# A change to a kernel

A Trainium2 kernel in raw Bass. Each change is traced through the code before it is run; then its result is given, and at the end why.

## The inputs

From the reference program:

~~~python
D_MODEL = 1024
BATCH = 1
SEQ = 1024
DEPTH = 2
DEC_BATCH = 1
DEC_SEQ = 64
PAST_LEN = 256
CHUNK = 64
HEAD_DIM = 64
D_MIX = D_MODEL
RMS_EPS = 1e-6
NEG_INF = -1e30
N_EVEN = (DEPTH + 1) // 2
N_ODD = DEPTH // 2
H_A = (D_MIX // 2) // HEAD_DIM
KVH_A = 2
G_A = H_A // KVH_A
WINDOW = 128
A_LEFT = WINDOW // CHUNK
A_KEEP = min(WINDOW, PAST_LEN)
T5_BUCKETS = 32
T5_MAX_DIST = 128
C_B = D_MIX // 2
H_B = C_B // HEAD_DIM
DECAY_LORA = 64
ICLR_LORA = 64
VRES_LORA = 32
GATE_LORA = 128
LNX_EPS = 64e-5
B_SPLITS = (C_B, DECAY_LORA, C_B, C_B, ICLR_LORA, GATE_LORA)
B_PROJ = sum(B_SPLITS)
H_C = (D_MIX // 2) // HEAD_DIM
C_LEFT = 8
C_KEEP = min(C_LEFT * CHUNK, PAST_LEN)
REL_CLIP = 128
C_D = D_MIX // 2
CONV_W = 31
LN_EPS = 1e-5
D_FF = -(-8 * D_MODEL // (3 * 256)) * 256
E_SPLITS = (H_A * HEAD_DIM, KVH_A * HEAD_DIM, KVH_A * HEAD_DIM, B_PROJ)
O_SPLITS = (H_C * HEAD_DIM, H_C * HEAD_DIM, H_C * HEAD_DIM, 2 * C_D)
E_IN = sum(E_SPLITS)
O_IN = sum(O_SPLITS)
~~~

The reference program's inputs, by name, type and shape:

~~~text
x_prompt: float32 [1, 1024, 1024]
x_sample: float32 [1, 64, 1024]
cache_a_k: float32 [1, 1, 128, 2, 64]
cache_a_v: float32 [1, 1, 128, 2, 64]
state_b_wkv: float32 [1, 1, 8, 64, 64]
state_b_shift: float32 [1, 1, 1792]
cache_c_k: float32 [1, 1, 256, 8, 64]
cache_c_v: float32 [1, 1, 256, 8, 64]
state_d_conv: float32 [1, 1, 30, 512]
norm_mix_g: float32 [2, 1024]
norm_ffn_g: float32 [2, 1024]
norm_final_g: float32 [1024]
t5_table: float32 [32, 8]
w_in_e: float32 [1, 1024, 2560]
w_out_e: float32 [1, 1024, 1024]
a_sink: float32 [1, 8]
b_mu: float32 [1, 1792]
b_w0: float32 [1, 512]
b_w2: float32 [1, 64, 512]
b_a0: float32 [1, 512]
b_a2: float32 [1, 64, 512]
b_g2: float32 [1, 128, 512]
b_kk: float32 [1, 512]
b_ka: float32 [1, 512]
b_rk: float32 [1, 8, 64]
b_lnx_w: float32 [1, 512]
b_lnx_b: float32 [1, 512]
b_v0: float32 [0, 512]
b_v1: float32 [0, 512, 32]
b_v2: float32 [0, 32, 512]
w_in_o: float32 [1, 1024, 2560]
w_out_o: float32 [1, 1024, 1024]
c_rel_table: float32 [1, 8, 257]
d_dw_w: float32 [1, 31, 512]
d_dw_b: float32 [1, 512]
d_ln_g: float32 [1, 512]
d_ln_b: float32 [1, 512]
ffn_w_gate: float32 [2, 1024, 2816]
ffn_w_up: float32 [2, 1024, 2816]
ffn_w_down: float32 [2, 2816, 1024]
~~~

## The kernel

This version passes the check below. Parts that the changes do not touch are left out, as marked.

~~~python
from contextlib import ExitStack
import numpy as np
import concourse.bass as bass
from concourse import mybir
F32 = mybir.dt.float32
F32R = mybir.dt.float32r
ACT = mybir.ActivationFunctionType
ALU = mybir.AluOpType
AX = mybir.AxisListType.X
ds = bass.ds
P = 128
D = 1024
KT = D // P
SEQ = 1024
DEC = 64
NT = SEQ + DEC
CHUNK = 64
HD = 64
PAIRS = 4
# ... lines 20 to 26 left out
PBW = 1 + SEQ + 1 + DEC
W1 = PBW - 1
G3 = W1 // 3
WP = W1 - DEC + P
BLOCKS = 9
WAVE = 3
SLOTS = 3
TURN_LAG, VALUE_LAG = 2, 3
# ... lines 35 to 40 left out
LN_EPS = 1e-5
# ... lines 42 to 44 left out
UW = 2 * (TAPS - 1) + NT
# ... lines 46 to 54 left out
class Chain:
# ... lines 56 to 65 left out
    def loop(self, start, end, per, body):
# ... lines 67 to 70 left out
        first = self.n
# ... lines 72 to 74 left out
        assert self.n - first == per, (self.n - first, per)
        self.extra = 0
        self.n = first + per * (end - start)
def trunk(nc, d):
    ctx = ExitStack()
    with ctx:
        def at(name, shape, offset, dt=F32):
            return nc.alloc_sbuf_tensor_at(name, shape, dt, offset=offset, align_bytes=4)
        def sem(name):
            return ctx.enter_context(nc.semaphore(name))
        tok = 4 * NT
        H0 = 16512
        TMP0 = H0 + 2 * KT * tok
        tmp_bytes = 2 * tok + 4 * 384 * (3 + 2 + 2)
        BIG0 = TMP0 + tmp_bytes
        big_bytes = 12 * tok + 4 * 4 * UW + 4 * tok
        WR0 = BIG0 + big_bytes
        CO0 = WR0 + 6 * 4 * D
        h_hi = at("h_hi", [P, KT, NT], H0, F32R)
        h_lo = at("h_lo", [P, KT, NT], H0 + KT * tok, F32R)
        sumsq = at("sumsq", [P, NT], TMP0)
        rstd = at("rstd", [P, NT], TMP0 + tok)
        o = TMP0 + 2 * tok
        gate_t = at("gate_t", [P, NG, 384], o)
        up_t = at("up_t", [P, 2, 384], o + 4608)
        hid_t = at("hid_t", [P, 2, 384], o + 7680)
        shift_t = at("shift_t", [P, 2, W1], o)
        sq_t = gate_t
        x = at("x", [P, KT, NT], BIG0)
        hid0 = BIG0 + 8 * 4 * PBW
        hid_hi = at("hid_hi", [P, HID, NT], hid0, F32R)
        hid_lo = at("hid_lo", [P, HID, NT], hid0 + HID * tok, F32R)
        pb = at("pb", [P, NPB, PBW], BIG0)
        akvq = at("akvq", [P, 6, NT], BIG0 + NPB * 4 * PBW)
        cproj = at("cproj", [P, 12, NT], BIG0)
        u_buf = at("u_buf", [P, 4, UW], BIG0 + 12 * tok)
        z_buf = at("z_buf", [P, 4, NT], BIG0 + 12 * tok + 16 * UW)
        w_raw = [at(f"w_raw{s}", [P, KT, P], WR0 + s * 4 * D) for s in range(2)]
        w_hi = [at(f"w_hi{s}", [P, KT, P], WR0 + (2 + s) * 4 * D, F32R) for s in range(2)]
        w_lo = [at(f"w_lo{s}", [P, KT, P], WR0 + (4 + s) * 4 * D, F32R) for s in range(2)]
        cursor = [CO0]
# ... lines 116 to 118 left out
        def const(name, shape):
            size = 4 * int(np.prod(shape[1:]))
            if cursor[0] < keep_out[1] and cursor[0] + size > keep_out[0]:
                cursor[0] = keep_out[1]
            t = at(name, shape, cursor[0])
            cursor[0] += size
            return t
        ident = const("ident", [P, P])
        flip = const("flip", [P, P])
        ones = const("ones", [P, P])
# ... lines 129 to 137 left out
        rw_par = const("rw_par", [P, PAIRS, 9])
        rw_eps = const("rw_eps", [P, 2])
        conv_par = const("conv_par", [P, 4, TAPS + 3])
        sink = const("sink", [P, 8])
        zc0 = cursor[0]
        zc = at("zc", [P, ZW], zc0)
        vec_sb = const("vec_sb", [P, VEC_A + VEC_C])
        assert cursor[0] <= nc.sbuf_usable_end, (cursor[0], nc.sbuf_usable_end)
        cursor[0] = H0
        wa2 = at("wa2", [P, PAIRS * P], TMP0)
        g2 = at("g2", [P, PAIRS * P], TMP0 + 4 * PAIRS * P)
        keep_out[:] = [TMP0, TMP0 + 8 * PAIRS * P]
# ... lines 150 to 153 left out
        spare0 = cursor[0]
# ... lines 155 to 157 left out
        spare_end = cursor[0]
        sa0 = cursor[0]
        sa = [const("sa0", [P, 2, WAVE, 6, CHUNK])]
        bt_level = const("bt_level", [P, LEVELS - 1, 2 * WAVE, CHUNK])
        y_mid = at("y_mid", [P, W1], sa0)
        y_var = at("y_var", [P, W1], sa0 + 4 * W1)
# ... lines 164 to 166 left out
        akv = [const("akv0", [P, 2, WAVE, HD]), at("akv1", [P, 2, WAVE, HD], zc0)]
        sa += [at("sa1", [P, 2, WAVE, 6, CHUNK], spare0)]
        tm1 = spare0 + 4 * 2 * WAVE * 6 * CHUNK
        tm += [[at(f"tm1{b}", [P, 4, P], tm1 + 16 * P * b if b < 2 else zc0 + 24 * HD) for b in range(WAVE)]]
        assert tm1 + 2 * 16 * P <= spare_end and 6 * HD + 4 * P <= VEC_A + VEC_C
        wz = const("wz", [P, 2, WAVE, 2, HD])
        r_eff = const("r_eff", [P, WAVE, 2, CHUNK])
        m_all = const("m_all", [P, 2 * WAVE, HD])
        m_diag0 = cursor[0]
        m_diag = const("m_diag", [P, 2 * WAVE, HD])
        h_all = const("h_all", [P, 2 * WAVE, HD])
        s_all = const("s_all", [P, 2 * WAVE + 1, HD])
        bk_hat = const("bk_hat", [P, 2, WAVE * P])
        decay_end = const("decay_end", [P, 2 * BLOCKS])
        centre = const("centre", [P, P])
        state_in = const("state_in", [P, PAIRS, HD])
        state_out = const("state_out", [P, 2, PAIRS, HD])
        assert cursor[0] <= BIG0 , (cursor[0], BIG0)
        keep_out[:] = [0, 0]
        def attention_memory(tag, nb, heads, cache_blocks, v_width, heads_k, pt_blocks, vt_slots):
            cursor[0] = H0
            cols = nb * P + heads
# ... lines 189 to 195 stand in the diff
            return m
        mem_a = attention_memory("a", 2, 1, 1, P, 1, 4, 1)
        mem_c = attention_memory("c", 5, 0, 2, 4 * P, 4, 10, 2)
        bias_first = at("c_bias_first", [P, 2, 5 * P], o)
        bias_first_a = at("a_bias_first", [P, 2, 2 * P + 1], m_diag0)
        ln_t = const("ln_t", [P, 4, NT])
        ln_r = const("ln_r", [P, NT])
        assert cursor[0] <= BIG0, (cursor[0], BIG0)
        cursor[0] = hid0
        pick_a = const("pick_a", [P, VEC_A])
        pick_c = const("pick_c", [P, 3, VEC_C])
        table_a = const("table_a", [P, 8])
        table_c = const("table_c", [P, 3, 8])
        sq_first = const("sq_first", [P, KT, NT])
        assert cursor[0] <= WR0, (cursor[0], WR0)
        PS = ctx.enter_context(nc.psum_tensor("PS", [P, 8, 512], F32))
        x_home = nc.dram_tensor("x_home", (P, KT, NT), F32, kind="Internal").ap()
        vec_rows = [nc.dram_tensor(f"vec_rows{i}", (8, P, n), F32, kind="Internal") for i, n in enumerate((VEC_A, VEC_C))]
        names = """first_sums first_squares gains_loaded consts_loaded w_loaded0 w_loaded1 w_hi_ready w_lo_ready product_done evac_done
            h_hi_ready h_lo_ready sq_done sum_done stat_done stat_read ms_ready rstd_ready gate_ready
            u_ready hid_ready hid_hi_ready hid_lo_ready dve_chain barrier stored x_saved y_ready
            vec_done vec_copied vec_stored
            rw_loaded low_mixed squashed low_done sg_ready cum_ready exp_ready ksq_ready
            kks_ready ss_done log_ready root_ready affine_ready ymid_ready rk_ready bonus_done hat_ready tm_done tm_ready ab_done sa_ready
            x_init bt_ready y_done ysb_ready xprod_done xadd akv_done akv_ready wz_done wz_ready reff_done
            r_ready mh_done mdiag_ready hbd_ready mbd_ready s_init s_done s_new yb_done y_stored mean_done
# ... lines 222 to 228 stand in the diff
        x_loaded = [sem(f"x_loaded{g}") for g in range(NG)]
        stages = [("w_e", 20, KT, 0), ("w_oe", 8, KT, 0)]
        for k0, kn in FFN_GROUPS:
            stages += [("w_gu0", 2 * kn, KT, 2 * k0), ("w_d0", 8, kn, k0)]
        stages += [("w_o", 20, KT, 0), ("w_oo", 8, KT, 0)]
# ... lines 234 to 239 left out
        S_IN = [0, 2 + 2 * len(FFN_GROUPS)]
        def stage_groups(layer):
            first = S_IN[layer] + 2
            return [(first + 2 * i, first + 2 * i + 1, k0, kn) for i, (k0, kn) in enumerate(FFN_GROUPS)]
# ... lines 244 to 248 left out
        def pe_tile(pe, n, slot, kn, hi, lo, before=None):
# ... lines 250 to 264 left out
        def pe_stage(pe, s, hi, lo, before=None, norm=None):
# ... lines 266 to 278 left out
        def pe_first(pe):
# ... lines 280 to 289 left out
            for bank, c0, cn in ((6, 0, 512), (7, 512, VEC_C - 512)):
                if bank == 7:
                    pe.wait_ge(sm["vec_copied"], 1)
                for k in range(3):
                    last = pe.matmul(PS[0:8, bank, 0:cn], table_c[:, k, :], pick_c[:, k, c0:c0 + cn],
# ... lines 295 to 298 left out
        def pe_stats(pe, norm):
            for g, (c0, cn) in enumerate(GROUPS):
# ... lines 301 to 307 left out
                pe.matmul(PS[:, 6 + n % 2, 0:cn], ones[:, :], (sumsq if norm else rstd)[:, c0:c0 + cn],
# ... lines 309 to 315 left out
        def sp_tile(sp, s, slot, i):
            name, _, kn, first = stages[s]
# ... lines 318 to 320 left out
            src = d[name][i + first, :, :, :] if not name.startswith("w_d") else d[name][i, :, first:first + kn, :]
            sp.dma_start(w_raw[slot][:, 0:kn, :], src).then_inc(w_loaded[slot], 16)
# ... lines 323 to 331 left out
        def act_hi(act, j, slot, base, kn):
# ... lines 333 to 335 left out
            act.activation(w_hi[slot][:, 0:kn, :], w_raw[slot][:, 0:kn, :], ACT.Copy).then_inc(sm["w_hi_ready"], 1)
        def act_stage(act, s, work=None, begun=False, turn=None):
# ... lines 338 to 346 left out
            for slot in range(2):
# ... lines 348 to 350 left out
                if slot and turn:
                    turn()
                if n < n_tiles:
                    act_hi(act, 0, slot, bases[s + 1], tiles_k[n])
        def act_turn(act, norm, h, s):
            def turn():
# ... lines 357 to 359 left out
            return turn
# ... lines 361 to 386 left out
        def act_h(act, norm, h, order):
            for i, g in order:
                c0, cn = GROUPS[g]
                wait_x(act, norm, i, g)
                act.activation(h_hi[:, ds(i, 1), c0:c0 + cn], x[:, ds(i, 1), c0:c0 + cn], ACT.Copy,
                               scale=gains[:, norm, ds(i, 1)]).then_inc(sm["h_hi_ready"], 1)
        def dve_h(dve, norm, h, order, first):
            for n, (i, g) in enumerate(order):
                c0, cn = GROUPS[g]
                dve.wait_ge(sm["h_hi_ready"], first + (n + 1))
# ... lines 397 to 598 left out
        def dve_residual(dve, s, after=None, turn=None):
# ... lines 600 to 631 left out
        def dve_concat(dve, layer, first):
            for n, (i, g) in enumerate(by_group):
                dve.wait_ge(sm["h_hi_ready"], first + n + 1)
# ... lines 635 to 659 left out
        def act_squash(act):
            def work(j, slot):
                if isinstance(j, int) and j == stages[0][1] // 2 - 1 and slot:
                    act.wait_ge(sm["low_mixed"], 1)
                    act.activation(pb[0:HD, 12, 1:PBW], pb[0:HD, 12, 1:PBW], ACT.Tanh).then_inc(sm["squashed"], 1)
                    act.activation(pb[:, 13, 1:PBW], pb[:, 13, 1:PBW], ACT.Sigmoid).then_inc(sm["squashed"], 1)
            return work
        def rwkv_act(act):
# ... lines 668 to 688 left out
            def rate_gate(p):
# ... lines 690 to 692 left out
                bank = 0 if p else 3
# ... lines 694 to 712 left out
            def main(p, f):
                if p is not None:
                    act.wait_ge(sm["log_ready"], 2 * p if p else 1)
                    act.activation(kk_[:, 0:W1], kk_[:, 0:W1], ACT.Exp, scale=-0.5).then_inc(sm["root_ready"], 1)
                    act.wait_ge(sm["cum_ready"], p + 1)
                    act.activation(pinv[:, 0:W1], kt_[:, 0:W1], ACT.Exp, scale=DECAY).then_inc(sm["exp_ready"], 1)
# ... lines 719 to 723 left out
                if p is not None:
                    act.activation(at_rt[:, 1, 0:W1], kt_[:, 0:W1], ACT.Exp, scale=-DECAY).then_inc(sm["exp_ready"], 1)
                if f is not None:
# ... lines 727 to 729 left out
                    act.wait_ge(sm["log_ready"], 2 * f + 3 if p is not None else 2 * PAIRS)
                    act.activation(y_var[:, :], y_var[:, :], ACT.Exp, scale=-0.5).then_inc(sm["vroot_ready"], 1)
            def phase(m, back, front):
# ... lines 733 to 744 left out
                if front is not None:
                    for blk in range(WAVE):
                        act.wait_ge(sm["tm_done"], 3 * qf + (blk + 1))
                        act.activation(tm[front % 2][blk][:, :, :], PS[:, TM_BANKS[blk], :].rearrange("p (a b) -> p a b", a=4),
                                       ACT.Copy).then_inc(sm["tm_ready"], 1)
# ... lines 750 to 752 left out
                if back is not None:
                    act.wait_ge(sm["mh_done"], qb + 1)
                    act.activation(h_all[:, :, :].rearrange("p (b a) c -> p b a c", a=2),
                                   PS[:, 4:6, WAVE * HD:2 * WAVE * HD].rearrange("p a (b c) -> p b a c", c=HD),
                                   ACT.Copy).then_inc(sm["hbd_ready"], 1)
# ... lines 758 to 765 left out
                act.activation(akv[front % 2][:, :, :, :].rearrange("p h b c -> p (h b c)"), PS[:, 1, 0:6 * HD],
                               ACT.Copy).then_inc(sm["akv_ready"], 1)
                for l in range(LEVELS - 1):
                    for h in range(2):
                        act.wait_ge(sm["y_done"], 10 * qf + (2 * l + h + 1))
                        act.activation(y_sb[:, h, :, :].rearrange("p b c -> p (b c)"),
                                       PS[:, 2 * h, 0:WAVE * CHUNK], ACT.Copy).then_inc(sm["ysb_ready"], 1)
# ... lines 773 to 775 left out
        def rwkv_pool(pool):
            pool.wait_ge(sm["gated"], 1)
            for m in range(PAIRS):
                for w in range(3):
# ... lines 780 to 783 left out
                    pool.tensor_tensor(m_diag[:, :, :], eye[:, :].unsqueeze(1).broadcast_to([P, 2 * WAVE, CHUNK]),
                                       decay_end[:, 2 * WAVE * w:2 * WAVE * (w + 1)].unsqueeze(2)
                                       .broadcast_to([P, 2 * WAVE, CHUNK]), ALU.mult).then_inc(sm["mdiag_ready"], 1)
        def rwkv_pe(pe):
# ... lines 788 to 794 left out
            def decay_low(p):
                spread(wa2[0:HD, p * P:(p + 1) * P], halves[0], low, 0).then_inc(sm["low_done"], 1)
            def rate_low(p):
                if p:
                    pe.wait_ge(sm["sg_ready"], 2 * p + 1)
                spread(wa2[HD:P, p * P:(p + 1) * P], halves[1], low, 0 if p else 3).then_inc(sm["low_done"], 1)
# ... lines 801 to 836 left out
            values = pb[:, :, :].rearrange("p a c -> p (a c)")
            def intra(w, b):
                bank = 2 if b % 2 == 0 else 0
# ... lines 840 to 1011 left out
        def rwkv_dve(dve, chain):
# ... lines 1013 to 1025 left out
            def scan(p, first, count):
                if first == 0:
                    dve.wait_ge(sm["sg_ready"], 2 * p + 1)
                for c in range(first, min(first + count, NC)):
                    c0 = c * CHUNK if c < SEQ // CHUNK else W1 - DEC
                    scanned[p] = chain.step(dve.tensor_tensor_scan(kt_[:, c0:c0 + CHUNK], ones[:, 0:CHUNK],
# ... lines 1032 to 1034 left out
            def main(p, f):
                if p is not None:
                    n = chain.step(dve.memset(kt_[:, SEQ:W1 - DEC], 0.0))
# ... lines 1038 to 1056 left out
                    dve.tensor_copy(decay_end[:, 0:nq].unsqueeze(2),
# ... lines 1058 to 1078 left out
            def hats(w):
                for blk, n, c0 in wave_runs(w):
                    ends = decay_end[:, 2 * (WAVE * w + blk):2 * (WAVE * w + blk + n)]
                    for i, src in enumerate((bt_, kt_)):
                        ins = dve.tensor_tensor(
                            bk_hat[:, i, blk * P:(blk + n) * P].rearrange("p (a c) -> p a c", c=CHUNK),
                            src[:, c0:c0 + n * P].rearrange("p (a c) -> p a c", c=CHUNK),
                            ends.unsqueeze(2).broadcast_to([P, 2 * n, CHUNK]), ALU.mult)
                ins.then_inc(sm["hat_ready"], 1)
            def phase(m, back, front):
# ... lines 1089 to 1091 left out
                def read_intra(b):
                    bank = 2 if b % 2 == 0 else 0
                    dve.wait_ge(sm["ab_done"], 3 * qf + (b + 1))
                    dve.tensor_tensor(s[:, :, b, :, :].rearrange("p h a c -> p h (a c)"),
                                      PS[:, bank:bank + 2, 0:6 * CHUNK],
                                      sa_mask[:, :, :].rearrange("p a c -> p (a c)").unsqueeze(1)
                                      .broadcast_to([P, 2, 6 * CHUNK]), ALU.mult).then_inc(sm["sa_ready"], 1)
                def bt_mask(l):
                    dve.tensor_tensor(bt_level[:, l, :, :], s[:, :, :, 5, :].rearrange("p h b c -> p (h b) c"),
                                      level_mask[:, l:l + 1, :].broadcast_to([P, 2 * WAVE, CHUNK]), ALU.mult)\
                        .then_inc(sm["bt_ready"], 1)
                def new_state(c):
                    dve.wait_ge(sm["s_done"], 17 * m + (6 * back + c + 1))
                    to = 2 * WAVE if back == 2 and c == 3 else c + 1
                    dve.tensor_tensor(s_all[:, to, :], PS[:, 4, 0:HD], h_all[:, c, :], ALU.add)\
# ... lines 1107 to 1134 left out
                if front is not None:
# ... lines 1136 to 1139 left out
                    eyes = eye[:, :].unsqueeze(1).broadcast_to([P, WAVE, CHUNK])
# ... lines 1141 to 1144 left out
                if back is not None:
# ... lines 1146 to 1148 left out
                    dve.tensor_tensor(m_all[:, :, :].rearrange("p (b a) c -> p b a c", a=2),
                                      PS[:, 4:6, 0:WAVE * HD].rearrange("p a (b c) -> p b a c", c=HD),
                                      m_diag[:, :, :].rearrange("p (b a) c -> p b a c", a=2), ALU.add)\
                       .then_inc(sm["mbd_ready"], 1)
                if front is None:
                    for c in range(steps):
                        new_state(c)
                        if m + 1 < PAIRS:
                            scan(m + 1, 3 * c, 3)
                    if m + 1 < PAIRS:
# ... lines 1159 to 1186 left out
        STEPS = PAIRS * BLOCKS
        QN = NT // 4
        MEAN_STEP, VAR_STEP, ROOT_STEP = 18, 27, 31
        def shape_of(cfg, b):
            if b < BLOCKS - 1:
                n = min(b + 1, cfg["nb"])
                return P, n, 0, n * P
            return DEC, 0, cfg["cache"], cfg["cache"] * P + DEC
        def key_blocks(cfg, b):
            rows, own, cached, width = shape_of(cfg, b)
            if own:
                return [(h, i, P) for h in range(2) for i in range(own)]
            return [(h, i, P) for h in range(2) for i in range(cached)] + [(h, cached, DEC) for h in range(2)]
        def turns_through(cfg, n):
            return sum((len(key_blocks(cfg, i % BLOCKS)) + 3) // 4 for i in range(n))
        def each_step(*parts):
            for t in range(STEPS + max(lag for _, lag in parts)):
                for part, lag in parts:
                    if 0 <= t - lag < STEPS:
                        part(t - lag)
        def att_pe(pe, cfg):
            mem, nb, se = cfg["mem"], cfg["nb"], cfg["sems"]
            if cfg["sink"]:
                for bank in range(4):
                    pe.matmul(PS[:, bank, nb * P:nb * P + 1], ident[:, :], x0_mask[:, 0:1], start=True, stop=True)
            def scores(n):
                m, b = divmod(n, BLOCKS)
                rows, own, cached, width = shape_of(cfg, b)
                if b == BLOCKS - 1 and m == 0:
                    pe.wait_ge(sm["cache_loaded"], cfg["caches"])
                if cfg["norm"]:
# ... lines 1218 to 1223 stand in the diff
                else:
                    parts = [(lambda h, c0, cn: cfg["k_cache"](m)[halves[h], c0:c0 + cn], 0, cached * P),
                             (lambda h, c0, cn: cfg["keys"](m)[halves[h], SEQ + c0:SEQ + c0 + cn], cached * P, DEC)]
                for src, to, count in parts:
                    for c0 in range(0, count, 512):
                        cn = min(512, count - c0)
                        for h in range(2):
                            col = cfg["score_bank"](n, h) * 512 + to + c0
# ... lines 1232 to 1237 stand in the diff
                                                (ln_t, VAR_STEP, sm["lnv_done"], sm["lnq_ready"])):
# ... lines 1239 to 1268 stand in the diff
                blocks = key_blocks(cfg, b)
                k = turns_through(cfg, n)
# ... lines 1271 to 1282 stand in the diff
                m, b = divmod(n, BLOCKS)
# ... lines 1284 to 1290 stand in the diff
                vt = mem["vt"][:, m % cfg["vt_slots"], :, :]
                for i in range(count):
                    for h in range(2):
                        at_block = [j for j, (bh, bi, _) in enumerate(blocks) if (bh, bi) == (h, i)][0]
                        keys = blocks[at_block][2]
                        if own:
                            v = vt[:, b + 1 - own + i, halves[h]]
                        elif i < cached:
                            v = cfg["v_cache"](m)[:, i, halves[h]]
                        else:
# ... lines 1301 to 1308 stand in the diff
            def exps(n):
                m, b = divmod(n, BLOCKS)
                rows, own, _, width = shape_of(cfg, b)
                first, end = cfg["soft_cols"](own, width)
                i = n % SLOTS
                for h in range(2):
                    act.wait_ge(se["max_ready"], 2 * n + h + 1)
                    act.activation(mem["s"][0:rows, i, h, first:end], mem["s"][0:rows, i, h, first:end], ACT.Exp,
                                   scale=-1.0, bias=st[0:rows, i, 0, h:h + 1], accum_out=st[0:rows, i, 1, h:h + 1])\
                       .then_inc(se["exp_done"], 1)
            def evac(n):
                b = n % BLOCKS
                rows = shape_of(cfg, b)[0]
                blocks = key_blocks(cfg, b)
                k = turns_through(cfg, n)
                for c0 in range(0, len(blocks), 4):
                    act.wait_ge(se["pt_done"], k + c0 // 4 + 1)
                    if c0 == 0 and n >= 2:
                        act.wait_ge(se["pv_done"], n - 1)
                    piece = blocks[c0:c0 + 4]
                    bank = 4 + (k + c0 // 4) % 3
                    for keys in (P, DEC):
                        own = [i for i, e in enumerate(piece) if e[2] == keys]
                        if own:
                            a, z = own[0], own[-1] + 1
                            ins = act.activation(mem["pt"][0:keys, n % 2, c0 + a:c0 + z, 0:rows],
# ... lines 1335 to 1340 stand in the diff
                if n == STEPS - 2:
                    ln_silu(act, range(1))
                if n == STEPS - 1:
# ... lines 1344 to 1353 stand in the diff
            def masks(m):
                dve.wait_ge(bias_loaded[m], cfg["biases"])
                two = cfg["bias"](m)
                dve.memset(two[0:HD, :, nb * P - CHUNK:nb * P], NEG)
                ins = dve.memset(two[HD:P, :, 0:CHUNK], NEG)
                if cfg["sink"]:
                    ins = dve.tensor_scalar(two[:, :, nb * P:nb * P + 1], sink[:, 2 * m:2 * m + 2].unsqueeze(2),
                                            HD ** 0.5, None, ALU.mult)
                ins.then_inc(sm["mask_ready"], 1)
            def soft_scores(n):
                m, b = divmod(n, BLOCKS)
                rows, own, cached, width = shape_of(cfg, b)
                i = n % SLOTS
                blocks = own if own else cached + 1
                bias0 = (nb - blocks) * P
                first, end = cfg["soft_cols"](own, width)
                if b == 0 and m == 0:
                    masks(0)
                if b == 0:
                    dve.wait_ge(sm["mask_ready"], cfg["masks"] + m + 1)
                if b == 4 and m + 1 < PAIRS:
                    masks(m + 1)
                dve.wait_ge(se["sc_done"], n + 1)
                if n >= SLOTS:
                    dve.wait_ge(se["pt_done"], turns_through(cfg, n - SLOTS + 1))
                for h in range(2):
                    bank = cfg["score_bank"](n, h)
                    dve.tensor_tensor_reduce(
                        mem["s"][0:rows, i, h, first:end],
                        PS[0:rows, bank:bank + 2, :].rearrange("p a c -> p (a c)")[:, first:end],
                        cfg["bias"](m)[0:rows, h, cfg["bias_col"](bias0, first):cfg["bias_col"](bias0, first) + end - first],
                        -HD ** -0.5, 3e38, ALU.add, ALU.min, st[0:rows, i, 0, h:h + 1]).then_inc(se["max_ready"], 1)
                if cfg["norm"]:
                    norm_read(n)
            def norm_read(n):
                g = n - MEAN_STEP
# ... lines 1390 to 1402 stand in the diff
                    taps(2 if n % BLOCKS in (0, 1, 2, 8) else 1)
                    if ROOT_STEP < n <= ROOT_STEP + 4:
                        i = n - ROOT_STEP - 1
# ... lines 1406 to 1434 stand in the diff
            def run(count, tiles=PAIRS):
                for _ in range(count):
                    if state["next"] == len(TAP_LIST) or TAP_LIST[state["next"]][0] >= tiles:
                        return
                    m, t = TAP_LIST[state["next"]]
# ... lines 1440 to 1449 left out
                    elif t < TAPS - 1:
                        ins = dve.scalar_tensor_tensor(zc[:, :], u_buf[:, m, t:t + ZW], weight, zc[:, :],
                                                       ALU.mult, ALU.add)
                    else:
                        for a, b, z0 in ((0, SEQ, 0), (ZW - DEC, ZW, SEQ)):
                            ins = dve.scalar_tensor_tensor(z_buf[:, m, z0:z0 + b - a], u_buf[:, m, t + a:t + b], weight,
                                                           zc[:, a:b], ALU.mult, ALU.add)
                    state["last"] = chain.step(ins)
                    if state["next"] == len(TAP_LIST):
                        chain.wait(state["last"])
                        dve.memset(hid_t[:, 1, 383:384], 0.0).then_inc(sm["z_ready"], 1)
            return run
        def ln_pool(pool):
            for g in range(4):
                pool.wait_ge(sm["lnc_ready"], g + 1)
                z = z_buf[:, :, g * QN:(g + 1) * QN]
                pool.tensor_tensor(ln_t[:, :, g * QN:(g + 1) * QN], z, z, ALU.mult).then_inc(sm["lnq_ready"], 1)
        def ln_root(act):
            act.wait_ge(sm["lnr_ready"], 4)
            act.activation(ln_r[:, :], ln_r[:, :], ACT.Ln).then_inc(sm["lnz_ready"], 1)
            act.wait_ge(sm["lnz_ready"], 1)
            act.activation(ln_r[:, :], ln_r[:, :], ACT.Exp, scale=-0.5).then_inc(sm["lnz_ready"], 1)
        def ln_silu(act, tiles):
            for i in tiles:
# ... lines 1474 to 1481 stand in the diff
                     bias=lambda m: mem_a["bias"][:, 2 * m:2 * m + 2, :] if m else bias_first_a[:, :, :],
# ... lines 1483 to 1490 stand in the diff
                     keys=lambda m: cproj[:, m, :], k_cache=lambda m: mem_c["k_cache"][:, m, :],
                     q=lambda m: cproj[:, 8 + m, :], v=lambda m: cproj[:, 4 + m, :],
                     v_cache=lambda m: mem_c["v_cache"][:, :, m * P:(m + 1) * P])
        block = ctx.enter_context(nc.Block())
        @block.sync
        def _(sp):
# ... lines 1497 to 1502 left out
            for name, t in (("ones", ones), ("pick_a", pick_a), ("pick_c", pick_c), ("table_a", table_a),
                            ("table_c", table_c), ("mu", mu), ("shift_in", shift_in), ("rw_par", rw_par),
                            ("ident", ident), ("flip", flip), ("head_ones", head_ones), ("sa_mask", sa_mask),
                            ("level_mask", level_mask), ("eye", eye), ("x0_mask", x0_mask), ("conv_par", conv_par), ("sink", sink),
# ... lines 1507 to 1509 left out
            assert n_const == N_CONST
            for i in range(2, 20):
                sp_tile(sp, 0, i % 2, i)
                if i >= 4:
                    if i == 4:
                        sp.wait_ge(sm["vec_copied"], 3)
                    which, hd = divmod(i - 4, 8)
                    c0, cn = ((0, VEC_A), (VEC_A, VEC_C))[which]
                    sp.dma_start(vec_rows[which].ap()[hd:hd + 1, :, :],
                                 vec_sb[hd:hd + 1, c0:c0 + cn].unsqueeze(1).broadcast_to([1, P, cn]))\
# ... lines 1520 to 1524 left out
            sp.dma_start(d["out_akv"], akvq[:, 0:2, NT - 192:NT]).then_inc(sm["stored"], 16)
            def load_bias(m, to, which, nb, length):
                src = bass.AP(tensor=vec_rows[which], offset=2 * m * P * length + P - 1,
                              ap=[[length - 1, P], [P * length, 2], [1, nb * P]])
                sp.dma_start(to, src).then_inc(bias_loaded[m], 16)
            sp.wait_ge(sm["mbd_ready"], 3 * PAIRS)
            sp.wait_ge(sm["s_new"], 17 * PAIRS)
# ... lines 1532 to 1536 left out
            def attention_loads(mem, which, nb, length, kc, vc):
                for m in range(PAIRS):
                    if m:
                        load_bias(m, mem["bias"][:, 2 * m:2 * m + 2, 0:nb * P], which, nb, length)
                    if m == 0:
                        sp.dma_start(mem["k_cache"][:, :, :], d[kc]).then_inc(sm["cache_loaded"], 16)
                        sp.dma_start(mem["v_cache"][:, :, :], d[vc]).then_inc(sm["cache_loaded"], 16)
            attention_loads(mem_a, 0, 2, VEC_A, "a_kc", "a_vc")
# ... lines 1545 to 1561 left out
            attention_loads(mem_c, 1, 5, VEC_C, "c_kc", "c_vc")
            sp.dma_start(d["out_ckv"], cproj[:, 0:8, 512:NT]).then_inc(sm["stored"], 16)
# ... lines 1564 to 1578 left out
        def _(pe):
# ... lines 1580 to 1583 left out
            att_pe(pe, cfg_a)
# ... lines 1585 to 1592 left out
            att_pe(pe, cfg_c)
# ... lines 1594 to 1600 left out
        def _(act):
# ... lines 1602 to 1610 left out
            att_act(act, cfg_a)
            sync_all("act", act)
            act_concat(act, 0)
            act_stage(act, 1, turn=act_turn(act, 1, 2, 1))
# ... lines 1615 to 1642 left out
            att_act(act, cfg_c)
            sync_all("act", act)
            act_concat(act, 1)
            act_stage(act, S_IN[1] + 1, turn=act_turn(act, 3, 5, S_IN[1] + 1))
# ... lines 1647 to 1649 left out
        def _(pool):
            def squares(norm):
                return lambda j, slot: pool_sq(pool, norm, 2 * j + slot)
            pool_lo(pool, 0, 0, KT)
            pool_lo(pool, 1, 1, KT)
            pool.wait_ge(sm["consts_loaded"], N_CONST)
            pool_stage(pool, 0)
            sync_all("pool", pool)
            rwkv_pool(pool)
            sync_all("pool", pool)
            sync_all("pool", pool)
            pool_sq_start(pool, 1)
            pool_stage(pool, 1, squares(1))
            for n, (sg, sd, k0, kn) in enumerate(groups0):
                pool_hidden(pool, sg, 0, k0, kn)
                last = n == len(groups0) - 1
                if last:
                    pool_sq_start(pool, 2)
                pool_stage(pool, sd, squares(2) if last else None)
            pool_stage(pool, S_IN[1])
            sync_all("pool", pool)
            ln_pool(pool)
            sync_all("pool", pool)
            pool_sq_start(pool, 3)
            pool_stage(pool, S_IN[1] + 1, squares(3))
            for n, (sg, sd, k0, kn) in enumerate(groups1):
                pool_hidden(pool, sg, 1, k0, kn)
                last = n == len(groups1) - 1
                if last:
                    pool_sq_start(pool, 4)
                pool_stage(pool, sd, squares(4) if last else None)
        @block.vector
        def _(dve):
# ... lines 1683 to 1692 left out
            att_dve(dve, cfg_a)
# ... lines 1694 to 1697 left out
            dve_residual(dve, 1, turn=dve_turn(dve, 1, 2))
# ... lines 1699 to 1711 left out
            att_dve(dve, cfg_c, taps)
# ... lines 1713 to 1716 left out
            dve_residual(dve, S_IN[1] + 1, turn=dve_turn(dve, 3, 5))
# ... lines 1718 to 1729 left out
def shape_constants():
    i = np.arange(P)
    s, t = i[:, None], i[None, :]
    c = {"ident": np.eye(P), "flip": np.eye(P)[::-1], "ones": np.ones((P, P)), "head_ones": s // HD == t // HD}
    s, t = i[:, None] % CHUNK, i[None, :CHUNK]
    before, upto = s < t, s <= t
# ... lines 1736 to 1743 left out
    nb = 16
    exact = nb // 2
    n = np.abs(rel)
    nf = np.maximum(n, exact).astype(np.float32)
    large = exact + (np.log(nf / exact) / np.log(128 / exact) * (nb - exact)).astype(np.int32)
    bucket = np.where(rel > 0, nb, 0) + np.where(n < exact, n, np.minimum(large, nb - 1))
# ... lines 1750 to 1757 left out
def lay_out(a):
    f = {}
    cols = rwkv_columns()
    heads = np.concatenate([np.arange(h * HD, (h + 1) * HD) for h in HEAD_ORDER])
# ... lines 1762 to 1779 left out
    f["rw_par"] = np.stack([v.reshape(PAIRS, P).T for v in par], 2)
    par = list(a["d_dw_w"][0]) + [a["d_dw_b"][0], a["d_ln_g"][0], a["d_ln_b"][0]]
    f["conv_par"] = np.stack([v.reshape(4, P).T for v in par], 2)
    f["sink"] = np.broadcast_to(a["a_sink"][0][HEAD_ORDER], (P, 8))
# ... lines 1784 to 1791 left out
    f["state_in"] = a["state_b_wkv"][0, 0].reshape(PAIRS, 2, HD, HD).transpose(1, 3, 0, 2).reshape(P, PAIRS, HD)
# ... lines 1793 to 1799 left out
OUTPUTS = {"out_y": (P, KT, NT), "out_akv": (P, 2, 192), "out_state": (P, 2, PAIRS, HD), "out_shift": (P, 2, NPB),
           "out_ckv": (P, 8, 576), "out_conv": (P, 4, 2, TAPS - 1)}
def kernel(**inputs):
# ... lines 1803 to 1816 left out
    akv = [r["out_akv"][:, i].T.reshape(192, 2, HD) for i in range(2)]
    ckv = [token_major(r["out_ckv"][:, 4 * i:4 * i + 4]).reshape(576, 8, HD) for i in range(2)]
    wkv = r["out_state"].reshape(2, HD, 2, PAIRS, HD).transpose(2, 3, 0, 4, 1).reshape(2, 8, HD, HD)
    back = np.argsort(rwkv_columns())
# ... lines 1821 to 1827 left out
~~~

## The check

Each version is built for the chip and then run in the instruction-level simulator with its race detector on. The run must end, and the outputs must be finite and agree with the reference within bounds. A version can fail by a data race, a semaphore race, a deadlock, NaN or inf, wrong values, a read of memory that it has not written, or a refusal by the build. The simulator fills memory that was never written with NaN and refuses most reads of bytes that still belong to an earlier tile. The race detector takes semaphore waits and drains, with what follows from them, as order. Queue order serves between TensorE's matmuls and transposes, except in the row-tile case below; on another engine it does not order a compute instruction's write after an earlier compute instruction's read, whatever the distance. It also counts as data races, when nothing orders them, two engines on one PSUM bank and 32-partition quadrant, reads included; two matmuls from different row tiles of one tiling mode into one bank and quadrant; and two Pool instructions in which different Q7 cores both read or both write the same 16 partitions, the cores being counted from each operand's start partition. A wait on an engine's compute instruction covers its earlier compute instructions. Most reads of SBUF or PSUM bytes last written under another tensor's name are refused, padding included.

## Change 1, to the kernel above

~~~diff
--- before.py
+++ after.py
@@ -189,7 +189,7 @@
             m = {}
             for name, shape in [("s", [P, SLOTS, 2, cols]), ("bias", [P, 8, cols]), ("vt", [P, vt_slots, BLOCKS, P]),
                                 ("k_cache", [P, heads_k, cache_blocks * P]), ("v_cache", [P, cache_blocks, v_width]),
-                                ("pt", [P, 2, pt_blocks, P]), ("diag", [P, SLOTS, 2, P]),
+                                ("pt", [P, 2, pt_blocks, P]), ("scale", [P, P]),
                                 ("stat", [P, SLOTS, 3, 2])]:
                 m[name] = const(f"{tag}_{name}", shape)
             assert cursor[0] <= BIG0, (cursor[0], BIG0)
@@ -222,7 +222,7 @@
             yc_ready var_done vroot_ready zg_done gated state_ready
             cache_loaded mask_ready u_edge cstate_loaded lnm_done z_ready lnc_ready lnv_done lnr_ready lnq_ready lnz_ready silu_ready""".split()
         sm = {n: sem(n) for n in names}
-        at_names = "zero_col vtr_done vt_ready sc_done max_ready exp_done inv_ready diag_ready pt_done pt_ev pv_done o_ev"
+        at_names = "vt_ready sc_done max_ready exp_done inv_ready pt_done pt_ev pv_done scale_ready o_ev"
         at_sems = [{n: sem(f"{tag}_{n}") for n in at_names.split()} for tag in "ac"]
         bias_loaded = [sem(f"bias_loaded{m}") for m in range(PAIRS)]
         w_loaded = [sm["w_loaded0"], sm["w_loaded1"]]
@@ -1218,6 +1218,7 @@
                     norm_sums(n)
                 if n >= cfg["score_sets"]:
                     pe.wait_ge(se["max_ready"], 2 * (n - cfg["score_sets"]) + 2)
+                    pe.wait_ge(se["vt_ready"], min(n - cfg["score_sets"] + 1, cfg["v_turns"]))
                 if own:
                     parts = [(lambda h, c0, cn: cfg["keys"](m)[halves[h], (b + 1 - own) * P + c0:(b + 1 - own) * P + c0 + cn],
                               cfg["first_col"](own), width)]
@@ -1232,6 +1233,9 @@
                             last = pe.matmul(PS[0:rows, col // 512, col % 512:col % 512 + cn],
                                              cfg["q"](m)[halves[h], b * P:b * P + rows], src(h, c0, cn),
                                              start=True, stop=True)
+                if n < cfg["v_turns"]:
+                    bank, c0 = cfg["v_turn"](n)
+                    last = pe.transpose(PS[0:rows, bank, c0:c0 + P], cfg["v"](m)[:, b * P:b * P + rows], ident[:, :])
                 last.then_inc(se["sc_done"], 1)
             def norm_sums(n):
                 for src, first, done, ready in ((z_buf, MEAN_STEP, sm["lnm_done"], None),
@@ -1239,30 +1243,20 @@
                     g = n - first
                     if not 0 <= g <= 4:
                         continue
-                    if g > 1:
-                        pe.wait_ge(sm["lnc_ready"] if ready is None else sm["lnr_ready"], g if g == 4 else g - 1)
+                    if g:
+                        pe.wait_ge(sm["lnc_ready"] if ready is None else sm["lnr_ready"], g)
                     if g == 4:
                         continue
                     pe.wait_ge(se["max_ready"], 2 * n)
+                    pe.wait_ge(se["vt_ready"], n)
                     if ready is None:
                         pe.wait_ge(sm["z_ready"], 1)
                     else:
                         pe.wait_ge(ready, g + 1)
                     for i in range(4):
-                        last = pe.matmul(PS[:, 1 + 2 * (g % 2), P:P + QN], ones[:, :], src[:, i, g * QN:(g + 1) * QN],
+                        last = pe.matmul(PS[:, 1, P:P + QN], ones[:, :], src[:, i, g * QN:(g + 1) * QN],
                                          start=i == 0, stop=i == 3)
                     last.then_inc(done, 1)
-            def turn_v(n):
-                m, b = divmod(n, BLOCKS)
-                if cfg["shared_v"] and m:
-                    return
-                rows = P if b < BLOCKS - 1 else DEC
-                if n >= VALUE_LAG + 1:
-                    pe.wait_ge(se["o_ev"], n - VALUE_LAG)
-                elif n:
-                    pe.wait_ge(se["vt_ready"], n)
-                pe.transpose(PS[0:rows, 7, 0:P], cfg["v"](m)[:, b * P:b * P + rows], ident[:, :])\
-                  .then_inc(se["vtr_done"], 1)
             def turn(n):
                 m, b = divmod(n, BLOCKS)
                 rows = shape_of(cfg, b)[0]
@@ -1271,12 +1265,12 @@
                 first = cfg["first_col"](shape_of(cfg, b)[1])
                 for i, (h, kb, keys) in enumerate(blocks):
                     if i == 0 or h != blocks[i - 1][0]:
-                        pe.wait_ge(se["diag_ready"], 2 * n + h + 1)
+                        pe.wait_ge(se["exp_done"], 2 * n + h + 1)
                     if i % 4 == 0 and k + i // 4 >= 3:
                         pe.wait_ge(se["pt_ev"], k + i // 4 - 2)
-                    last = pe.matmul(PS[0:keys, 4 + (k + i // 4) % 3, (i % 4) * P:(i % 4) * P + rows],
-                                     mem["s"][0:rows, n % SLOTS, h, first + kb * P:first + kb * P + keys],
-                                     mem["diag"][0:rows, n % SLOTS, h, 0:rows], start=True, stop=True)
+                    last = pe.transpose(PS[0:keys, 4 + (k + i // 4) % 3, (i % 4) * P:(i % 4) * P + rows],
+                                        mem["s"][0:rows, n % SLOTS, h, first + kb * P:first + kb * P + keys],
+                                        ident[0:rows, 0:rows])
                     if i % 4 == 3 or i == len(blocks) - 1:
                         last.then_inc(se["pt_done"], 1)
             def values(n):
@@ -1284,7 +1278,7 @@
                 rows, own, cached, width = shape_of(cfg, b)
                 blocks = key_blocks(cfg, b)
                 pe.wait_ge(se["pt_ev"], turns_through(cfg, n + 1))
-                pe.wait_ge(se["vt_ready"], min(n + VALUE_LAG + 1, cfg["v_turns"]))
+                pe.wait_ge(se["vt_ready"], min(n + 1, cfg["v_turns"]))
                 if n:
                     pe.wait_ge(se["o_ev"], n)
                 count = len(blocks) // 2
@@ -1301,8 +1295,11 @@
                             v = vt[0:DEC, BLOCKS - 1, halves[h]]
                         last = pe.matmul(PS[halves[h], 7, 0:rows], v, mem["pt"][0:keys, n % 2, at_block, 0:rows],
                                          start=i == 0, stop=i == count - 1, skip_group_check=True)
-                last.then_inc(se["pv_done"], 1)
-            each_step((scores, 0), (turn_v, 0), (turn, TURN_LAG), (values, VALUE_LAG))
+                pe.wait_ge(se["inv_ready"], n + 1)
+                pe.transpose(PS[:, 7, P:P + rows],
+                             mem["stat"][0:rows, n % SLOTS, 2, :].unsqueeze(2).broadcast_to([rows, 2, HD]),
+                             ident[0:rows, 0:rows]).then_inc(se["pv_done"], 1)
+            each_step((scores, 0), (turn, TURN_LAG), (values, VALUE_LAG))
         def att_act(act, cfg):
             mem, se = cfg["mem"], cfg["sems"]
             st = mem["stat"]
@@ -1335,6 +1332,10 @@
                                                  PS[0:keys, bank, a * P:z * P]
                                                  .rearrange("p (a c) -> p a c", c=P)[:, :, 0:rows], ACT.Copy)
                     ins.then_inc(se["pt_ev"], 1)
+            def scale(n):
+                rows = shape_of(cfg, n % BLOCKS)[0]
+                act.wait_ge(se["pv_done"], n + 1)
+                act.activation(mem["scale"][:, 0:rows], PS[:, 7, P:P + rows], ACT.Copy).then_inc(se["scale_ready"], 1)
             def norm(n):
                 if n == ROOT_STEP:
                     ln_root(act)
@@ -1344,10 +1345,10 @@
                     ln_silu(act, range(1, 4))
             if cfg["norm"]:
                 act.activation(ln_r[:, 0:1], ident[:, 0:1], ACT.Exp)
-                each_step((exps, 0), (evac, TURN_LAG), (lambda n: norm(n) if n == ROOT_STEP else None, 0),
+                each_step((exps, 0), (evac, TURN_LAG), (scale, VALUE_LAG), (lambda n: norm(n) if n == ROOT_STEP else None, 0),
                           (lambda n: norm(n) if n != ROOT_STEP else None, TURN_LAG))
             else:
-                each_step((exps, 0), (evac, TURN_LAG))
+                each_step((exps, 0), (evac, TURN_LAG), (scale, VALUE_LAG))
         def att_dve(dve, cfg, taps=None):
             mem, nb, se = cfg["mem"], cfg["nb"], cfg["sems"]
             st = mem["stat"]
@@ -1390,13 +1391,12 @@
                 if 0 <= g < 4:
                     dve.wait_ge(sm["lnm_done"], g + 1)
                     z = z_buf[:, :, g * QN:(g + 1) * QN]
-                    bank = 1 + 2 * (g % 2)
-                    dve.scalar_tensor_tensor(z, PS[:, bank:bank + 1, P:P + QN].broadcast_to([P, 4, QN]), -1.0 / 512, z,
+                    dve.scalar_tensor_tensor(z, PS[:, 1:2, P:P + QN].broadcast_to([P, 4, QN]), -1.0 / 512, z,
                                              ALU.mult, ALU.add).then_inc(sm["lnc_ready"], 1)
                 g = n - VAR_STEP
                 if 0 <= g < 4:
                     dve.wait_ge(sm["lnv_done"], g + 1)
-                    dve.tensor_scalar(ln_r[:, g * QN:(g + 1) * QN], PS[:, 1 + 2 * (g % 2), P:P + QN], 1.0 / 512, LN_EPS,
+                    dve.tensor_scalar(ln_r[:, g * QN:(g + 1) * QN], PS[:, 1, P:P + QN], 1.0 / 512, LN_EPS,
                                       ALU.mult, ALU.add).then_inc(sm["lnr_ready"], 1)
             def more_taps(n):
                 if cfg["norm"]:
@@ -1406,29 +1406,29 @@
                         dve.wait_ge(sm["lnz_ready"], 2)
                         dve.tensor_tensor(z_buf[:, i, :], z_buf[:, i, :], ln_r[:, :], ALU.mult)\
                            .then_inc(sm["lnc_ready"], 1)
-            def diagonal(n):
+            def shares(n):
                 rows = shape_of(cfg, n % BLOCKS)[0]
                 i = n % SLOTS
                 dve.wait_ge(se["exp_done"], 2 * n + 2)
+                if n >= SLOTS:
+                    dve.wait_ge(se["pv_done"], n - SLOTS + 1)
                 dve.reciprocal(st[0:rows, i, 2, :], st[0:rows, i, 1, :]).then_inc(se["inv_ready"], 1)
-                dve.wait_ge(se["inv_ready"], n + 1)
-                for h in range(2):
-                    dve.tensor_scalar(mem["diag"][0:rows, i, h, 0:rows], ident[0:rows, 0:rows],
-                                      st[0:rows, i, 2, h:h + 1], None, ALU.mult).then_inc(se["diag_ready"], 1)
             def stage_v(n):
                 m, b = divmod(n, BLOCKS)
-                if cfg["shared_v"] and m:
+                if n >= cfg["v_turns"]:
                     return
                 rows = P if b < BLOCKS - 1 else DEC
-                dve.wait_ge(se["vtr_done"], n + 1)
-                dve.tensor_copy(mem["vt"][0:rows, m % cfg["vt_slots"], b, :], PS[0:rows, 7, 0:P])\
+                bank, c0 = cfg["v_turn"](n)
+                dve.wait_ge(se["sc_done"], n + 1)
+                dve.tensor_copy(mem["vt"][0:rows, m % cfg["vt_slots"], b, :], PS[0:rows, bank, c0:c0 + P])\
                    .then_inc(se["vt_ready"], 1)
             def out(n):
                 m, b = divmod(n, BLOCKS)
                 rows = shape_of(cfg, b)[0]
-                dve.wait_ge(se["pv_done"], n + 1)
-                dve.tensor_copy(cfg["q"](m)[:, b * P:b * P + rows], PS[:, 7, 0:rows]).then_inc(se["o_ev"], 1)
-            each_step((stage_v, 0), (soft_scores, 0), (diagonal, 1), (out, VALUE_LAG), (more_taps, 0))
+                dve.wait_ge(se["scale_ready"], n + 1)
+                dve.tensor_tensor(cfg["q"](m)[:, b * P:b * P + rows], PS[:, 7, 0:rows], mem["scale"][:, 0:rows],
+                                  ALU.mult).then_inc(se["o_ev"], 1)
+            each_step((soft_scores, 0), (stage_v, 0), (shares, 1), (more_taps, 0), (out, VALUE_LAG))
         TAP_LIST = [(m, t) for m in range(PAIRS) for t in range(TAPS)]
         def conv_taps(dve, chain):
             state = {"next": 0, "last": None}
@@ -1474,8 +1474,8 @@
                 act.wait_ge(sm["lnc_ready"], 4 + i + 1)
                 act.activation(z_buf[:, i, :], z_buf[:, i, :], ACT.Silu, scale=conv_par[:, i, TAPS + 1:TAPS + 2],
                                bias=conv_par[:, i, TAPS + 2:TAPS + 3]).then_inc(sm["silu_ready"], 1)
-        cfg_a = dict(nb=2, cache=1, mem=mem_a, sems=at_sems[0], sink=True, norm=False, caches=32, biases=16, masks=0, shared_v=True, vt_slots=1,
-                     v_turns=BLOCKS, score_sets=2, score_bank=lambda n, h: 2 * (n % 2) + h,
+        cfg_a = dict(nb=2, cache=1, mem=mem_a, sems=at_sems[0], sink=True, norm=False, caches=32, biases=16, masks=0, vt_slots=1,
+                     v_turns=BLOCKS, v_turn=lambda n: (2 * (n % 2) + 1, 3 * P), score_sets=2, score_bank=lambda n, h: 2 * (n % 2) + h,
                      first_col=lambda own: P if own == 1 else 0,
                      soft_cols=lambda own, width: (P if own == 1 else 0, 2 * P + 1),
                      bias_col=lambda bias0, first: first,
@@ -1483,8 +1483,8 @@
                      keys=lambda m: akvq[:, 0, :], k_cache=lambda m: mem_a["k_cache"][:, 0, :],
                      q=lambda m: akvq[:, 2 + m, :], v=lambda m: akvq[:, 1, :],
                      v_cache=lambda m: mem_a["v_cache"][:, :, :])
-        cfg_c = dict(nb=5, cache=2, mem=mem_c, sems=at_sems[1], sink=False, norm=True, caches=64, biases=32, masks=PAIRS, shared_v=False, vt_slots=2,
-                     v_turns=STEPS, score_sets=1, score_bank=lambda n, h: 2 * h,
+        cfg_c = dict(nb=5, cache=2, mem=mem_c, sems=at_sems[1], sink=False, norm=True, caches=64, biases=32, masks=PAIRS, vt_slots=2,
+                     v_turns=STEPS, v_turn=lambda n: (3, P), score_sets=1, score_bank=lambda n, h: 2 * h,
                      first_col=lambda own: 0, soft_cols=lambda own, width: (0, width),
                      bias_col=lambda bias0, first: bias0,
                      bias=lambda m: mem_c["bias"][:, 2 * m:2 * m + 2, :] if m else bias_first[:, :, :],
~~~

### Trace

1. The diff, in order.
- Memory: `diag` ([P, SLOTS, 2, P], 768 words per partition) becomes `scale` ([P, P], 128 words).
- Semaphores: `zero_col`, `vtr_done` and `diag_ready` go; `scale_ready` comes.
- `scores`: added wait on `vt_ready`; V transpose into `v_turn(n)`, before `sc_done`.
- `norm_sums`/`norm_read`: bank 1 only, with wait `if g:`.
- `turn_v` removed; `turn` transposes unnormalised exponentials with `ident`.
- `values`: waits `inv_ready`, transposes broadcast reciprocals into bank 7, columns P:P+rows.
- ACT `scale` copies that to `mem["scale"]`.
- DVE: `shares` replaces `diagonal`, `stage_v` reads the score banks, `out` multiplies; `more_taps` moves ahead of `out`.
- Configs: `v_turn` added, `shared_v` removed.

2. V turn columns. In cfg_a, scores end at column 256 (the sink column) and the turn takes 384 to 511 of bank 1 or 3. In cfg_c, head 1 occupies bank 2 and columns 0 to 127 of bank 3, and the turn takes 128 to 255 of bank 3. Nothing overlaps. DVE may read bank 3 in `stage_v(n)` while PE starts `scores(n+1)`? cfg_c waits `vt_ready` ≥ n+1 there; cfg_a reuses the bank two steps later and waits `min(n - 1, 9)` at n. Closed. The K=128 transpose and the K=64 head-1 scores share a bank, but in different tiling modes; the two heads keep separate banks.

3. Bank 7. `values(n)` waits `o_ev` ≥ n, writes columns 0:rows, then the transpose writes P:P+rows and raises `pv_done`. ACT `scale(n)` waits `pv_done` n+1, and DVE `out(n)` waits `scale_ready` n+1. PE, ACT and DVE take turns. The transpose may clear the written bits, but both value sums are complete by then. `mem["scale"]` is single, yet `scale(n)` follows `pv_done` n+1, which follows `o_ev` n, hence `out(n-1)`.

4. Operand rules. `out` has one PSUM input and one SBUF input, both F32. The reciprocal's transpose has input [rows, 2, 64] and output [128, rows]: partition h·64+c receives 1/sum of head h, matching `halves[h]`. The step-0 free dimension is an element step within a partition, as an operand may have; whether the builder checks the rank of a transpose is not printed.

5. Stat slots. `shares(n)` writes field 2 of slot n%3 after `pv_done` ≥ n-2, which is `values(n-3)`. At n=3 that is `pv_done` ≥ 1. The rewrite of field 1 by `exps(n)` follows `max_ready` of step n, which DVE raises after `shares(n-3)`. Both are ordered.

6. Deadlock? At step t, PE runs `scores(t)`, `turn(t-2)`, `values(t-3)`. The last needs `shares(t-3)` (DVE step t-2), `evac(t-3)` (ACT step t-1) and `out(t-4)` (DVE step t-1). `out(t-4)` needs `scale(t-4)` (ACT step t-1), which needs `values(t-4)` (PE step t-1). Every dependence goes backwards. `more_taps(32)` waits `lnz_ready` 2, from ACT step 31 after `scale(28)`, which needs only PE step 31. No cycle.

7. Norm bank. `norm_sums(19)` waits `lnc_ready` ≥ 1, raised by `norm_read(18)`, before rewriting bank 1; at g=4 it waits for 4 before scores overwrite the bank. The variance side uses `lnr_ready` likewise. Single buffering holds.

8. Space: shrinking `diag` moves what follows it. `mem_c` is laid from H0=16512, then `ln_t` and `ln_r` follow by `const`. Do they still avoid `bias_first` at `o`?
- tok=4·1088=4352; TMP0=16512+16·4352=86144; o=TMP0+2·4352=94848.
- `bias_first` is 2·640·4=5120 bytes: [94848, 99968).
- `mem_c` words before: 3840+5120+2304+1024+1024+2560+768+18=16658, so 66632 bytes, ending at 83144. `ln_t` (17408 bytes) ended at 100552, so `ln_r` began past `bias_first`.
- After: 16018 words, 64072 bytes, ending at 80584. `ln_t` is [80584, 97992) and `ln_r` [97992, 102344).
So `ln_r` now begins inside `bias_first`, at word 786: head 1, column 146. `keep_out` is [0, 0], so `const` does not skip it, and the only assert is against BIG0.

9. Is the overlap live? `ln_t` overlapped before too, but Pool first writes it after `lnc_ready`, from step 18, when `bias_first` (m=0, steps 0 to 8) is finished. The late `ln_r` writes start at step 27. However, `att_act` has `act.activation(ln_r[:, 0:1], ident[:, 0:1], ACT.Exp)` for cfg_c before any step. It writes word 786 of `bias_first` on all partitions, waiting for no `bias_loaded`.

10. Who else touches that word? The DMA filling `bias_first` writes all 640 columns of both heads. Its only printed completion wait is DVE's `dve.wait_ge(bias_loaded[m], cfg["biases"])` in `masks(0)`, after ACT may already have run the warm-up. `attention_loads` skips the load at m=0, so the load's issue is in a left-out SP line. A barrier after issue alone would not order its landing: the Trainium skill's DMA page makes the full semaphore count the sign that data has landed. On the printed waits, the ACT write and the DMA write are unordered.

11. If an unseen wait does order them, with the DMA first, `soft_scores(3)` reads `bias_first` columns 128 to 639 of head 1, including 146. The ACT write precedes that read, through `exp_done`. The read would meet bytes last written under `ln_r`: a refused read, or a bias replaced by e or 1. Either order leaves a fault unless the DMA is certain to land later.

12. mem_a: nothing is allocated after its tensors, and `bias_first_a` lies at `m_diag0` while the block only shrinks. No similar overlap is created by this change.

13. Weighing: the new PSUM and semaphore protocol closes everywhere traced. The moved `ln_r` is the fault: its warm-up write falls in `bias_first`. The first meeting should be ACT's write against the bias DMA, a data race; a refused read under another name at step 3 is the alternative if a hidden wait orders the two writes.

Verdict before the run: it fails with a data race (chance of passing: 6 in 100).

### Result

The version was refused by the build.

~~~text
AssertionError: matmul: the stationary operand (lhsT) lowers to [[18, 128], [1, 2], [0, 64]], which must be a [K, M] pattern with exactly one free dimension (got 3 dims including the partition dim); slice or rearrange lhsT so its free dims merge (the compiler back end: "RHS AP can only have one free dimension")
  line 1584, in _: att_pe(pe, cfg_a)
  line 1302, in att_pe: each_step((scores, 0), (turn, TURN_LAG), (values, VALUE_LAG))
  line 1206, in each_step: part(t - lag)
  line 1299, in values: pe.transpose(PS[:, 7, P:P + rows],
~~~

## Trying a fix

The build refuses the added `pe.transpose` in `values`: its stationary operand `[[18, 128], [1, 2], [0, 64]]` has partition step 18, the SLOTS·3·2 words of `stat`, then two free dimensions, where one is allowed. Steps 1 and 0 do not merge. The `unsqueeze(2).broadcast_to([rows, 2, HD])` line set it off; no other printed stationary operand has that form. The repair must put each reciprocal on its 64 partitions with one free dimension: one identity matmul per head, with operand `[[18, rows], [0, 64]]`, reaches the same `halves[h]`, needing no extra buffer. Separately, steps 8 to 10 hold: `ln_r` starts at 97992, within `bias_first`, which ends at 99968. Moving the cursor to that end before `ln_r` restores separation and leaves `diag` removed.

~~~diff
--- before.py
+++ after.py
@@ -200,4 +200,5 @@
         bias_first_a = at("a_bias_first", [P, 2, 2 * P + 1], m_diag0)
         ln_t = const("ln_t", [P, 4, NT])
+        cursor[0] = max(cursor[0], o + 4 * 2 * 5 * P)
         ln_r = const("ln_r", [P, NT])
         assert cursor[0] <= BIG0, (cursor[0], BIG0)
@@ -1297,7 +1298,9 @@
                                          start=i == 0, stop=i == count - 1, skip_group_check=True)
                 pe.wait_ge(se["inv_ready"], n + 1)
-                pe.transpose(PS[:, 7, P:P + rows],
-                             mem["stat"][0:rows, n % SLOTS, 2, :].unsqueeze(2).broadcast_to([rows, 2, HD]),
-                             ident[0:rows, 0:rows]).then_inc(se["pv_done"], 1)
+                for h in range(2):
+                    last = pe.matmul(PS[halves[h], 7, P:P + rows],
+                                     mem["stat"][0:rows, n % SLOTS, 2, h:h + 1].broadcast_to([rows, HD]),
+                                     ident[0:rows, 0:rows], start=True, stop=True)
+                last.then_inc(se["pv_done"], 1)
             each_step((scores, 0), (turn, TURN_LAG), (values, VALUE_LAG))
         def att_act(act, cfg):
~~~

Each head's operand has one free dimension, and its output uses the same partition half as the value sums, which are already complete. The second matmul raises `pv_done` and covers the first. `ln_r` becomes [99968, 104320), past `bias_first` and inside the bytes `ln_t` and `ln_r` held before the change; the BIG0 limit holds. The remaining risk is a builder rule on the step of 0 or a hidden fault at unprinted lines, so passing is likely. Chance of passing: 82 in 100.

The patched version passed the check.

The run confirms that one free dimension with step 0 is accepted as a stationary operand, and that the whole patched version passes the check; it was not run on a chip. The patch cures the refusal. It gives up the single transpose for two identity matmuls and starts `ln_r` 1976 bytes later; the bytes between `ln_t` and `ln_r` are the end of `bias_first`. No run tested the `ln_r` hunk alone, so its need is not proven.

## Why change 1 failed

The rule comes from the message: free dimensions of a stationary operand must merge into one. Two merge only if the outer step equals the inner step times the inner count; here that is 0·64 = 0, and the outer step is 1. Before the change, DVE read the reciprocals as pointer scalars in `diagonal`, and PE met them only inside `diag`, so no broadcast reached the PE.

On a chip. The build refuses this version, so no program exists and nothing reaches a chip.

The trace in hindsight. Step 4 went wrong. It took up the right operand and left it with "whether the builder checks the rank of a transpose is not printed". It accepted a step-0 dimension on the general ground that later dimensions step within a partition, without asking whether this operand could be the [K, M] stationary matrix. The other printed transposes and matmuls give the PE a stationary operand with one free run; the rule itself is printed only in the message. Step 13 is wrong with it: it names the moved `ln_r` as the fault and expects a data race as the first failure.

The overlap found in step 8 is recounted and stands: 80584 + 17408 = 97992, below 99968. The refusal came first and the patched version has the overlap removed, so no run shows whether it is a race. The pass does not settle that either, since both hunks were tried together.

To carry over. When a matmul or transpose gains a broadcast or multi-dimensional stationary input, write its [step, count] list and test whether the free dimensions merge into one. A repeat of each of several values does not merge: issue one instruction per value, or materialise the repeats first.
